# A change to a kernel

A Trainium2 kernel in raw Bass. Each change is traced through the code before it is run; then its result is given, and at the end why.

## The inputs

From the reference program:

~~~python
D_MODEL = 1024
BATCH = 1
SEQ = 512
DEPTH = 1
GRID_W = 64
CTX_LEN = 256
SSD_EXPAND = 2
D_INNER = SSD_EXPAND * D_MODEL
SSD_HEADDIM = 64
SSD_HEADS = D_INNER // SSD_HEADDIM
SSD_GROUPS = 4
SSD_STATE = 128
SSD_CONV = 5
SSD_CHUNK = 128
D_BC = SSD_GROUPS * SSD_STATE
D_XBC = D_INNER + 2 * D_BC
POOL_WINDOWS = (2, 4, 8, 16)
POOL_WIDTH = D_MODEL
POOL_GROUPS = len(POOL_WINDOWS)
POOL_GROUP_DIM = POOL_WIDTH // POOL_GROUPS
IN_SPLITS = (D_INNER, D_INNER + D_XBC, D_INNER + D_XBC + 2 * SSD_HEADS,
             D_INNER + D_XBC + 2 * SSD_HEADS + POOL_WIDTH)
IN_COLS = IN_SPLITS[-1] + 2 * D_MODEL
MOE_GROUPS = 4
MOE_EXPERTS_PER_GROUP = 8
MOE_EXPERTS = MOE_GROUPS * MOE_EXPERTS_PER_GROUP
MOE_TOP_K = 2
D_EXPERT = 512
MOE_BLOCK = 256
DEEPNORM_ALPHA = (2.0 * DEPTH) ** 0.25
DEEPNORM_BETA = (8.0 * DEPTH) ** -0.25
NORM_EPS = 1e-5
HEAD_DIM = 64
ATTN_HEADS = 8
ATTN_WIDTH = ATTN_HEADS * HEAD_DIM
ROPE_DIM = HEAD_DIM // 4
ROPE_THETA = 500000.0
HG_HEADS = 4
def setup_inputs(seed=0):
    out = dict(first_inputs(seed))
    for name, value in second_inputs(seed + 1).items():
        if name != "x":
            out[name + "_2"] = value
    return out
def setup_inputs(seed=0):
    import zlib
    import numpy as np
    out = dict(_drawn_inputs(seed))
    spreads = {}
    factors = {'ctx': 3.192,
     'conv_b': 4.468,
     'd_skip': 3.529,
     'b_router_group': 4.961,
     'b_router_expert': 6.749,
     'ffn1_norm_2': 5.463,
     'mix_norm_2': 3.493,
     'q_norm_2': 8.0,
     'k_norm_2': 8.0,
     'hg_out_norm_2': 7.486,
     'ffn2_norm_2': 7.761}
    for name, (base, spread) in spreads.items():
        noise = np.random.default_rng([zlib.crc32(name.encode()), seed]).standard_normal(out[name].shape)
        drawn = base * np.exp(spread * noise) if base else spread * noise
        out[name] = __import__('jax').numpy.asarray(drawn.astype(out[name].dtype))
    for name, factor in factors.items():
        out[name] = (out[name] * factor).astype(out[name].dtype)
    return out
~~~

## The kernel

This version passes the check below. Parts that the changes do not touch are left out, as marked.

~~~python
from contextlib import ExitStack
import numpy as np
import concourse.bass as bass
from concourse import mybir
F32 = mybir.dt.float32
FR = mybir.dt.float32r
I32 = mybir.dt.int32
U32 = mybir.dt.uint32
ALU = mybir.AluOpType
ACT = mybir.ActivationFunctionType
AX = mybir.AxisListType
ALPHA = 2.0 ** 0.25
# ... lines 13 to 16 left out
NPAIR = 4
NBLK = 32 + NOV
NRAW = 4
NMORE = 5
NHL = 5
# ... lines 22 to 61 left out
class Signal:
    def __init__(self, sem, counted, step=1):
        self.sem, self.counted, self.step = sem, counted, step
        self.n, self.at = 0, {}
    def next(self, key=None):
        self.n += self.step
        if key is not None:
            self.at[key] = self.n
        return self.sem, self.step
    def mark(self, key):
        self.at[key] = self.n
    def when(self, key):
        return self.sem, self.counted.get(key, 1)
    def now(self):
        return self.sem, self.n
class Engine:
    def __init__(self, e):
        self.e, self.passed = e, {}
    def wait_ge(self, sem, value):
        if value > self.passed.get(sem.name, 0):
            self.e.wait_ge(sem, value)
            self.passed[sem.name] = value
class Banks:
    def __init__(self, banks, counted):
        self.banks, self.counted = banks, counted
        self.free = [(i, None, None) for i in range(len(banks))]
        self.of = {}
    def take(self, pe, key):
        i, signal, done = self.free.pop(0)
        if signal is not None:
# ... lines 92 to 94 left out
    def give(self, key, signal, done):
        self.free.append((self.of[key], signal, done))
# ... lines 97 to 114 left out
class Plan:
    def __init__(self, events):
        self.keys = [(key, kind) for what, key, kind in events if what == "take"]
        self.slot, self.before, self.half, self.half_before = [], [], [], []
        self.taken, self.done, self.lends, self.backs = {}, {}, [], []
        self.index = {key: n for n, (key, _kind) in enumerate(self.keys)}
        self.raw_free, self.half_free = [(i, None) for i in range(NRAW)], [(i, None) for i in range(NHL)]
        self.split, self.at = 0, 0
        kinds = [what for what, _k, _r in events]
        held = kinds.index("hold") if "hold" in kinds else len(kinds)
        until_hold = kinds[:held].count("take")
        self.limit = until_hold
        self.slots_now = NRAW
        for e, (what, key, _kind) in enumerate(events):
            if what == "take":
                self.advance()
                self.at += 1
                self.advance()
                self.taken[key] = self.split
            elif what == "done":
                n = self.index[key]
                if self.keys[n][1] == "raw":
                    self.raw_free.append((self.slot[n], n))
                else:
                    self.half_free.append((self.half[n], n))
                self.advance()
                self.done[key] = self.split
            elif what == "hold":
                self.limit = len(self.keys)
                self.advance()
            elif what == "lend":
                self.lends.append(len(self.slot))
                self.slots_now = NRAW + NMORE * (len(self.backs) + 1)
                self.raw_free += [(NRAW + NMORE * len(self.backs) + i, None) for i in range(NMORE)]
                back = [w for w, _k, _r in events].index("back", e)
                self.limit = len([w for w, _k, _r in events[:back] if w == "take"])
            else:
                self.raw_free = [x for x in self.raw_free if x[0] < NRAW]
                self.slots_now = NRAW
                self.limit = until_hold
                self.advance()
                self.backs.append(self.split)
    def advance(self):
        while len(self.slot) < self.limit and self.raw_free:
            slot, before = self.raw_free.pop(0)
            self.slot.append(slot)
            self.before.append(before)
        while self.split < min(len(self.slot), self.at + AHEAD):
            n = self.split
            half, before = None, None
            if self.keys[n][1] != "raw":
                if not self.half_free:
                    break
                half, before = self.half_free.pop(0)
                if self.slot[n] < self.slots_now:
                    self.raw_free.append((self.slot[n], n))
            self.half.append(half)
# ... lines 172 to 178 stand in the diff
        for n in range(6 * len(small)):
# ... lines 180 to 192 stand in the diff
        for name, a in tiles:
            n = len(self.order)
            self.tile_of[(j, name, a)] = n
            if not self.small[j]:
                self.first[n] = len(self.part_of)
                self.part_of += [(n, 0), (n, 1)]
            self.order.append((j, name, a))
        self.group[(kind, j)] = len(self.ends)
        self.ends.append(len(self.part_of))
    def upto(self, kind, j):
        g = self.group[(kind, j)]
        return min(self.ends[g] + AHEAD, self.ends[min(g + 1, len(self.ends) - 1)])
    def raw(self, n):
        return self.slots[self.at[n]]
    def free(self, sp, n):
        if n in self.first:
            sp.wait_ge(*self.w_lo.when(self.first[n] + 1))
        elif n >= 0:
            sp.wait_ge(*self.pe_out.when(("tile", n)))
# ... lines 212 to 223 stand in the diff
        return self.halves[:, i, 0, :], self.halves[:, i, 1, :], self.raw(n)[:, 1024 * p:1024 * p + 1024], n
    def hi(self, act, end):
# ... lines 226 to 232 stand in the diff
            self.hi_made += 1
    def lo(self, dve, end):
        while self.lo_made < end:
            h = self.lo_made
            hi, lo, raw, _n = self.part(h)
            dve.wait_ge(*self.w_hi.when(h))
            self.nc.vector.tensor_tensor(lo, raw, hi.bitcast(F32), ALU.subtract).then_inc(*self.w_lo.next(h))
            self.lo_made += 1
    def split(self, pe, j, name, a, k):
        h = self.first[self.tile_of[(j, name, a // 2)]] + a % 2
        pe.wait_ge(*self.w_lo.when(h))
        hi, lo, _raw, _n = self.part(h)
# ... lines 245 to 251 stand in the diff
        self.kept = kept
        self.pe_out, self.dve_out, self.act_out = pe_out, dve_out, act_out
        self.gathered, self.scattered = gathered, scattered
class Tile:
    def __init__(self, n, key, hi, lo):
        self.n, self.key, self.hi, self.lo = n, key, hi, lo
class Weights:
    def __init__(self, nc, I, source, slots, halves, events, loads, w_hi, w_lo, pe_out):
        self.nc, self.I, self.source, self.slots, self.halves = nc, I, source, slots, halves
        self.loads, self.w_hi, self.w_lo, self.pe_out = loads, w_hi, w_lo, pe_out
        self.events, self.plan = [], Plan(events)
        self.n = self.loaded = self.hi_made = self.lo_made = 0
    def raw(self, slot, shape):
        w = shape[1] * shape[2]
        return self.slots[slot][:, 0:w].rearrange("p (a b) -> p a b", a=shape[1])
    def take(self, pe, *key, kind="split"):
        n = self.n
        self.n += 1
        self.events.append(("take", key, kind))
        slot, half = (self.plan.slot[n], self.plan.half[n]) if self.plan.keys else (0, 0)
        shape = resolve(self.I, key).shape
        w = shape[1] * shape[2]
        if kind == "raw":
            pe.wait_ge(*self.loads[slot].when(n))
            return Tile(n, key, self.raw(slot, shape), None)
        pe.wait_ge(*(self.w_hi if kind == "whole" else self.w_lo).when(n))
        return Tile(n, key, *(self.halves[:, half, j, 0:w].rearrange("p (a b) -> p a b", a=shape[1]) for j in range(2)))
    def done(self, tile):
        self.events.append(("done", tile.key, None))
        self.pe_out.mark(("used", tile.n))
    def lend(self):
        self.events.append(("lend", None, None))
    def take_back(self):
        self.events.append(("back", None, None))
    def hold(self):
        self.events.append(("hold", None, None))
    def number(self):
        plan = Plan(self.events)
        for n, (_key, kind) in enumerate(plan.keys):
            self.loads[plan.slot[n]].next(n)
            if kind != "raw":
                self.w_hi.next(n)
            if kind == "split":
                self.w_lo.next(n)
    def load(self, sp, end):
        plan = self.plan
        while self.loaded < min(end, len(plan.keys)):
            n = self.loaded
            key, slot, before = plan.keys[n][0], plan.slot[n], plan.before[n]
            if before is not None and plan.keys[before][1] == "raw":
                sp.wait_ge(*self.pe_out.when(("used", before)))
            elif before is not None:
                sp.wait_ge(*(self.w_hi if plan.keys[before][1] == "whole" else self.w_lo).when(before))
            source = self.source(key)
            self.nc.sync.dma_start(self.raw(slot, source.shape), source).then_inc(*self.loads[slot].next(n))
            self.loaded += 1
# ... lines 308 to 311 left out
    def views(self, n):
# ... lines 313 to 315 left out
        return self.halves[:, h, 0, 0:w], self.halves[:, h, 1, 0:w], self.slots[self.plan.slot[n]][:, 0:w]
# ... lines 317 to 324 left out
    def hi(self, act, *key, taken=False, itself=False):
        while self.hi_made < (self.upto(key) if itself else self.end(key, taken)):
            n = self.hi_made
            self.hi_made += 1
            if self.plan.keys[n][1] == "raw":
                continue
            hi, _lo, raw = self.views(n)
            act.wait_ge(*self.loads[self.plan.slot[n]].when(n))
            if self.plan.half_before[n] is not None:
                act.wait_ge(*self.pe_out.when(("used", self.plan.half_before[n])))
            self.nc.scalar.activation(hi, raw, ACT.Copy).then_inc(*self.w_hi.next(n))
    def lo(self, dve, *key, taken=False, itself=False):
        while self.lo_made < (self.upto(key) if itself else self.end(key, taken)):
            n = self.lo_made
            self.lo_made += 1
            if self.plan.keys[n][1] != "split":
                continue
            hi, lo, raw = self.views(n)
            dve.wait_ge(*self.w_hi.when(n))
            self.nc.vector.tensor_tensor(lo, raw, hi.bitcast(F32), ALU.subtract).then_inc(*self.w_lo.next(n))
def build(nc, I, outT, counted):
    first = counted is None
# ... lines 347 to 349 left out
    with ctx:
# ... lines 351 to 357 left out
        pe, dve, act, pool, sp = (Engine(e) for e in (nc.tensor, nc.vector, nc.scalar, nc.gpsimd, nc.sync))
        pe_out, dve_out, act_out, pool_out = (signal(n) for n in ("pe_out", "dve_out", "act_out", "pool_out"))
# ... lines 360 to 362 left out
        x_load = [signal(f"x_load{i}", 16) for i in range(8 + NPAIR)]
        x_hi, x_lo = signal("x_hi"), signal("x_lo")
# ... lines 365 to 378 left out
        at = [0]
        def place(name, shape, dt=F32, off=None):
            w = 1
            for x in shape[1:]:
                w *= x
            o_ = at[0] if off is None else off
            w = (w + 7) // 8 * 8
            if off is None:
                at[0] += w
            assert o_ + w <= WORDS, (name, o_ + w)
            return nc.alloc_sbuf_tensor_at(name, shape, dt, offset=base + 4 * o_)
        cur = [0]
        def here(name, shape, dt=F32):
            w = 1
            for x in shape[1:]:
                w *= x
            t_ = place(name, shape, dt, off=cur[0])
            cur[0] += (w + 7) // 8 * 8
            return t_
        def phase(start):
            cur[0] = start
# ... lines 400 to 407 left out
        raw = place("raw", [128, NRAW, 1024])
        HLB = place("HLB", [128, NHL, 2, 1024], FR)
        km = place("km", [128, NKM])
        pc = place("pc", [128, NPC])
        pr = place("pr", [128, NPR])
        HT_AT = at[0]
        HTh = place("HTh", [128, 8, 512], FR)
        HTl = place("HTl", [128, 8, 512], FR)
        mod = place("mod", [128, 48, 2])
        sm = place("sm", [128, 80])
        wk = place("wk", [128, 4, 2])
        gi = place("gi", [128, 4, 8], U32)
        vi = place("vi", [128, 4, 8], U32)
        eidi = place("eidi", [128, NOV + 1], I32)
        ix = place("ix", [128, 2, NBLK], U32)
        ixs = place("ixs", [128, 2, NBLK], U32)
        WROW, WROWS = (place("WROW" + p, [128, NBLK]) for p in ("", "S"))
        eids = place("eids", [128, 32], I32)
        SQ = place("SQ", [128, 512])
        RA = place("RA", [128, 512])
        TMP_AT = at[0]
        TMP = [place(f"tmp{i}", [128, 512]) for i in range(6)]
        DEC = at[0]
        dec = place("dec", [128, 6, 64])
        acs2 = place("acs2", [128, 4, 2, 64])
        acs = acs2[:, :, 0, :]
        src = place("src", [128, 4, 64])
        eacs = place("eacs", [128, 4, 64])
        tw = place("tw", [128, 4, 64])
        etot = place("etot", [128, 4, 64])
        cw = place("cw", [128, 2, 64])
        ats = place("ats", [128, 512], FR)
        oneh = place("oneh", [128, 64, 1], FR)
        DEC_END = at[0]
        W0 = at[0]
        XT = place("XT", [128, 8, 512])
        W1 = at[0]
# ... lines 445 to 459 left out
        CTt = here("CTt", [128, 512])
        Bt = here("Bt", [128, 4, 128])
        CBT = here("CBT", [128, 512])
        XC = here("XC", [128, 2, 512])
        Bc = here("Bc", [128, 2, 128])
        ST = [here(f"ST{d}", [128, 512]) for d in range(2)]
        XCW = here("XCW", [128, 2, 512])
        CA.append(here("CA2", [128, 776]))
        dg = here("dg", [128, 8])
        coef = here("coef", [128, 4, 8])
        FB = [here(f"FB{i}", [128, 512]) for i in range(2)]
        SC = here("SC", [128, 8, 32])
        assert cur[0] <= W0 + 4096 + 8192
        E4 = [[TMP[0], TMP[1]], [TMP[2], TMP[3]]]
        SE = [TMP[2], TMP[3]]
        DG = TMP[2]
        MROW = XCW[:, 0, :]
        TQ = [TMP[4], TMP[5]]
        ZB = [SQ2, RA]
        phase(W1)
        ACC = here("ACC", [128, 8, 512])
        AT = cur[0]
        YL_ = here("YL_", [128, 8, 512], FR)
        YH = here("YH", [128, 8, 512], FR)
        phase(W0)
        UU = [[here(f"U{i}{p}", [128, 4, 256], FR) for p in "hl"] for i in range(2)]
        phase(AT)
        YPh = here("YPh", [128, 8, 512], FR)
        YPl = here("YPl", [128, 8, 512], FR)
        DD = [[here(f"D{i}{p}", [128, 2, 512], FR) for p in "hl"] for i in range(2)]
        EARLY_YZ, SPARE = 6, 3
        phase(AT + 8192)
        YZB = [here(f"YZB{i}", [128, 512]) for i in range(EARLY_YZ)]
        phase(AT + 8192)
        YHs = here("YHs", [128, SPARE, 512], FR)
        YLs = here("YLs", [128, SPARE, 512], FR)
        phase(AT + 8192)
        MGs = here("MGs", [128, 4, 2, 512], FR)
        phase(AT)
        MGt = here("MGt", [128, 4, 2, 512], FR)
        MG = [(MGs if k < 4 else MGt)[:, k % 4, :, :] for k in range(8)]
        phase(W1 + 2048)
        HR = here("HR", [128, 4, 1024])
        rt = here("rt", [128, 5500])
        LGT = here("LGT", [36, 512])
        assert cur[0] <= AT + 8192
        phase(W1)
# ... lines 507 to 525 stand in the diff
        phase(W1)
        FAh = here("FAh", [128, 11, 512], FR)
        FAl = here("FAl", [128, 11, 512], FR)
        phase(W1)
        HV = here("HV", [128, 4, 512])
        MX = here("MX", [128, 8, 512])
        RST = here("RST", [128, 512])
        AT2 = cur[0]
        QT = here("QT", [128, 4, 512])
        KT = here("KT", [128, 4, 512])
        VV = here("VV", [128, 4, 512])
        AL = here("AL", [128, 1280])
        CS = here("CS", [128, 2, 512])
        PT = [here(f"PT{i}", [128, 4, 128]) for i in range(2)]
        MS = [here(f"ms{i}", [128, 8]) for i in range(3)]
        PB = [TMP[0], TMP[1], here("PB2", [128, 512])]
        AL_AT = [0, 128, 384, 768]
        phase(DEC)
        GG, EX, ATT, HGB = (here("hg" + n_, [128, 512])[:, :] for n_ in "abcd")
        RN = here("RN", [128, 512])
        assert cur[0] <= DEC_END
        phase(DEC)
        RC = here("RC", [128, 4, 512])
        assert cur[0] <= DEC_END
        phase(DEC)
        PICK = here("PICK", [128, 512], FR)
        YOh, YOl = (here("YO" + p, [128, 8, 128], FR) for p in "hl")
        assert cur[0] <= DEC_END
        phase(DEC)
        IDR = here("IDR", [128, 384], FR)
        SHIFT = [IDR[:, 128:384], IDR[:, 0:256]]
        ZZ = here("ZZ", [128, 8, 64])
        RR = here("RR", [128, 1024])
        MU_STD = here("MU_STD", [128, 512])
        assert cur[0] <= DEC_END
        QS = [EX, GG]
        QD, KD, KW, FF = TMP[2][:, :], TMP[3][:, :], TMP[4][:, :], TMP[5][:, :]
        KWT = RA[:, :].rearrange("p (t n) -> p t n", t=4)
        REC = SQ[:, :]
        SS = [CS[:, i // 4, (i % 4) * 128:(i % 4 + 1) * 128] for i in range(8)]
        phase(AT2)
        MXh = here("MXh", [128, 8, 512], FR)
        MXl = here("MXl", [128, 8, 512], FR)
        ro = [0]
        def rc(*shape):
            w = 1
            for x in shape:
                w *= x
            v = rt[:, ro[0]:ro[0] + w]
            ro[0] += w
            assert ro[0] <= 5500
# ... lines 577 to 626 left out
        ring = Weights(nc, I, lambda k: resolve(I, k),
                       [raw[:, i, :] for i in range(NRAW)] + [early[:, i, :] for i in range(NMORE)], HLB,
# ... lines 629 to 646 left out
        def pe_modulation(blocks):
# ... lines 648 to 657 left out
            for b in blocks:
                bank = psum.take(pe, ("mrow", b))
                pe.wait_ge(*act_out.when("silu"))
                for a in range(4):
                    w = ring.take(pe, "wada", b, a, kind="raw")
# ... lines 663 to 680 left out
        def pe_start():
# ... lines 682 to 684 left out
            for q in range(FIRST):
                first_tiles.append(ring.take(pe, "wz", q))
# ... lines 687 to 701 left out
        def pe_modulation_later():
            for b in range(4, 12):
                bank = psum.take(pe, ("mrow", b))
                for a in range(4):
                    w = ring.take(pe, "wada", b, a, kind="raw")
# ... lines 707 to 769 left out
        PLACE = {xc: n % 3 for n, xc in enumerate(xc for order in ORDER for _kind, xc in order)}
# ... lines 771 to 780 left out
        def pe_scan(gap):
# ... lines 782 to 828 left out
            for g in range(4):
                made = []
                for kind, xc in ORDER[g]:
# ... lines 832 to 843 left out
                    made.append((kind, xc))
# ... lines 845 to 869 left out
                for step in range(4):
                    cs_ = (step, 3 - step)
                    for d in range(2):
                        bank = psum.take(pe, ("off", g, step, d))
# ... lines 874 to 877 left out
                        mm(bank[:, :], CTt[:, cols(cs_[d])], ST[d][:, :], start=True, stop=True).then_inc(
                            *pe_out.next(("off", g, step, d)))
# ... lines 880 to 890 left out
                    for d in range(2):
                        psum.give(("off", g, step, d), dve_out, ("tq", g, step, d))
# ... lines 893 to 907 left out
                pe_out.mark(("scanned", g))
# ... lines 909 to 917 left out
        def pe_branches(gating):
            pe_out.mark("scan")
# ... lines 920 to 939 left out
            for s_ in range(5):
                if s_ < 4:
                    g = s_
                    U = UU[g % 2]
                    ws = [ring.take(pe, "pm", g, a, kind="whole") for a in range(2)]
# ... lines 945 to 989 left out
            for c in range(8):
# ... lines 991 to 996 left out
                if c == 2:
                    raw_wr = ring.take(pe, "wr", 1, kind="raw")
# ... lines 999 to 1035 left out
        def pe_router():
            def rows(i, q):
                bank = psum.take(pe, ("hr", i, q))
                pe.wait_ge(*dve_out.when("shifts"))
                for k in range(4):
                    for part in (HTh, HTl):
                        pair = bank[:, 256 * (k // 2):256 * (k // 2) + 256]
                        ins = mm(pair, part[:, 4 * q + k, cols(i)], SHIFT[k % 2], start=(k == 0 and part is HTh), stop=False)
# ... lines 1044 to 1089 left out
            pe_out.mark("offset")
# ... lines 1091 to 1114 left out
        def pe_weight_row():
# ... lines 1116 to 1121 left out
            pe_out.mark("routed")
        def first_ranks(p):
            return km[:, KM["ident"] + 64 * (p % 2):KM["ident"] + 64 * (p % 2) + 32]
        def pe_slots():
            bank = psum.take(pe, "slots")
# ... lines 1127 to 1130 left out
            ins.then_inc(*pe_out.next("slots"))
            psum.give("slots", dve_out, "ixs")
# ... lines 1133 to 1139 left out
        def pe_experts(tiles, psum, S, blocks):
            def turn_in(j):
                i = j % 2
                for q in range(1 if tiles.small[j] else 2):
# ... lines 1144 to 1148 left out
                    psum.give(("xg", j, q), S.act_out if tiles.small[j] else S.dve_out, ("xg", j, q))
            def gate_up(j):
                for name in ("eg", "eu"):
                    bank = psum.take(pe, (name, j))
                    for a in range(4):
# ... lines 1154 to 1161 left out
                        S.pe_out.mark(("part", h))
                        if S.kept and j == 0 and name == "eg" and a == 1:
                            pe_weight_row()
                            pe_slots()
                psum.give(("eg", j), S.act_out, ("silu", j))
                psum.give(("eu", j), S.dve_out, ("g", j))
            def small_gate_up(j):
                pe.wait_ge(*S.act_out.when(("xg", j, 0)))
                bank = psum.take(pe, ("gu", j))
                for a in range(2):
                    n0, gate = tiles.whole(pe, j, "eg", a, 4)
                    n1, up = tiles.whole(pe, j, "eu", a, 4)
# ... lines 1174 to 1180 left out
                    ins.then_inc(*S.pe_out.next(("eg" if a == 0 else "eu", j, 3)))
                    S.pe_out.mark(("tile", n0))
                    S.pe_out.mark(("tile", n1))
                psum.give(("gu", j), S.dve_out, ("g", j))
            def turn_mid(j):
                bank = psum.take(pe, ("gt", j))
                pe.wait_ge(*S.dve_out.when(("g", j)))
                for k in range(2 if tiles.small[j] else 4):
                    ins = transpose(bank[:, cols(k)], GT[:, cols(k)], K("ident"))
                ins.then_inc(*S.pe_out.next(("gt", j)))
                psum.give(("gt", j), S.act_out if tiles.small[j] else S.dve_out, ("gt", j))
            def down(j):
                pe.wait_ge(*S.dve_out.when(("gt", j)))
                bs = [psum.take(pe, ("yo", j, n)) for n in range(2)]
                for k in range(4):
# ... lines 1196 to 1201 left out
                    S.pe_out.mark(("part", h))
                for n in range(2):
                    psum.give(("yo", j, n), S.dve_out if S.kept == j else S.act_out, ("yo", j, n))
            def small_down(j):
                pe.wait_ge(*S.act_out.when(("gt", j)))
                bank = psum.take(pe, ("yo", j, 1))
                for a in range(2):
                    n_, w = tiles.whole(pe, j, "ed", a, 2)
                    for kk in range(2):
                        k = 2 * a + kk
                        g = GTs[:, k % 2, 64 * (k // 2):64 * (k // 2) + 64]
# ... lines 1213 to 1215 left out
                    S.pe_out.mark(("tile", n_))
# ... lines 1217 to 1219 left out
            for j in range(len(blocks)):
                (small_gate_up if tiles.small[j] else gate_up)(j)
# ... lines 1222 to 1225 left out
                if j:
                    (small_down if tiles.small[j - 1] else down)(j - 1)
# ... lines 1228 to 1284 left out
        def pe_ffn_first(name, w1, w3, between):
            tiles = [(w_, f) for f in range(2) for w_ in (w1, w3)]
            ws = []
            for n, (w_, f) in enumerate(tiles):
                w = ring.take(pe, w_, f)
                ws.append(w)
# ... lines 1291 to 1303 left out
        def pe_ffn(name, w1, w3, w2, between=None):
# ... lines 1305 to 1307 left out
            for half in range(2):
# ... lines 1309 to 1333 left out
                if half == 0:
                    pe_out.mark(("down", name))
# ... lines 1336 to 1398 left out
        def pe_out_early():
            ws = []
            for c in range(EARLY_OUT):
                w = ring.take(pe, "wo2", c)
                ws.append(w)
# ... lines 1404 to 1471 left out
        def pe_mix():
            pe_out.mark("mix")
# ... lines 1474 to 1517 left out
            pe_out.mark("mixed")
# ... lines 1519 to 1548 left out
        def act_fill():
# ... lines 1550 to 1563 left out
            for s in spilled:
                s.mark("all")
# ... lines 1566 to 1640 left out
        def act_scan(gap):
# ... lines 1642 to 1686 left out
            chunks = [xc for order in ORDER for _kind, xc in order]
            for g in range(4):
                made = []
                for kind, xc in ORDER[g]:
# ... lines 1691 to 1708 left out
                    made.append((kind, xc))
# ... lines 1710 to 1856 left out
        def act_router():
# ... lines 1858 to 1864 left out
            for q in range(2):
# ... lines 1866 to 1871 left out
                if q == 0:
                    act.wait_ge(*dve_out.when("wt"))
                    activation(wt[:, :, 0:5], wt[:, :, 0:5], ACT.Exp).then_inc(*act_out.next("w"))
                    act_out.mark("routed")
# ... lines 1876 to 1880 left out
        def act_experts(tiles, psum, S, blocks):
            def turn_in(j):
                if j:
                    act.wait_ge(*S.pe_out.when(("eu", j - 1, 3)))
                if tiles.small[j]:
# ... lines 1886 to 1895 left out
            def last(j):
# ... lines 1897 to 1899 left out
                if tiles.small[j]:
# ... lines 1901 to 1920 left out
            for j in range(len(blocks)):
                tiles.hi(act, tiles.upto("gu", j))
# ... lines 1923 to 1927 left out
                if tiles.small[j]:
                    act.wait_ge(*S.pe_out.when(("eu", j, 3)))
                    activation(GT[:, 0:256], psum[("gu", j)][:, 0:256], ACT.Silu).then_inc(*S.act_out.next(("silu", j)))
                else:
                    act.wait_ge(*S.pe_out.when(("eg", j, 3)))
                    activation(GT[:, :], psum[("eg", j)][:, :], ACT.Silu).then_inc(*S.act_out.next(("silu", j)))
# ... lines 1934 to 1944 left out
                if tiles.small[j]:
                    activation(GTs, psum[("gt", j)][:, 0:256].rearrange("p (k n) -> p k n", k=2), ACT.Copy).then_inc(
# ... lines 1947 to 2145 left out
        def rest(out, whole, hi, key):
            tensor_tensor(out, whole, hi.bitcast(F32), ALU.subtract).then_inc(*dve_out.next(key))
# ... lines 2148 to 2195 left out
        def dve_start():
            nc.vector.memset(SC[:, :, :], 0.0).then_inc(*dve_out.next("sc0"))
            dve.wait_ge(*params_in.when("pc"))
            def rows(x, j, h, l, moved, key, ks):
                for k in list(ks) + [None]:
                    if k is not None:
                        tensor_scalar(x[:, k, :], x[:, k, :], mod[:, 8 + k, j:j + 1], mod[:, k, j:j + 1], ALU.mult,
                                      ALU.add).then_inc(*dve_out.next((moved, k)))
                    if k != ks[0]:
                        b = ks[-1] if k is None else k - 1
# ... lines 2206 to 2244 left out
        def dve_scan(gap):
# ... lines 2246 to 2314 left out
            chunks = [(kind, xc) for order in ORDER for kind, xc in order]
            for g in range(4):
                made = []
                for kind, xc in ORDER[g]:
# ... lines 2319 to 2324 left out
                    elif m > 2:
                        had, before = chunks[m - 3]
                        if had != "c":
                            dve.wait_ge(*pe_out.when(("turnc", before)))
                        if had != "x":
                            dve.wait_ge(*pool_out.when((had + "t", before % 4)))
# ... lines 2331 to 2342 left out
                    made.append((kind, xc))
# ... lines 2344 to 2378 left out
                for step in range(4):
                    cs_ = (step, 3 - step)
                    if step < 3:
# ... lines 2382 to 2386 left out
                        for d in range(2):
                            dve.wait_ge(*pe_out.when(("off", g, step, d)))
# ... lines 2389 to 2398 left out
                    for d in range(2):
                        dve.wait_ge(*pe_out.when(("off", g, step, d)))
                        if step:
                            dve.wait_ge(*pool_out.when(("y", g, step - 1, d)))
                        tensor_tensor(r8(TQ[d][:, :]), r8(psum[("off", g, step, d)][:, :]),
# ... lines 2404 to 2407 left out
                for h in range(8):
# ... lines 2409 to 2415 left out
                    if g == 3 and h in (3, 5, 7):
                        dve.wait_ge(*pe_out.when(("off", 3, 3, 1)))
# ... lines 2418 to 2420 left out
                dve_out.mark(("y", g))
                dve_out.mark(("scanned", g))
# ... lines 2423 to 2568 left out
        def dve_router():
# ... lines 2570 to 2746 left out
            dve_out.mark("routed")
# ... lines 2748 to 2750 left out
        def dve_slots():
            dve.wait_ge(*pe_out.when("slots"))
            tensor_scalar(ixf, psum["slots"][:, 64:64 + 2 * NBLK].rearrange("p (a n) -> p a n", a=2), 2.0, K("half", 1),
# ... lines 2754 to 2759 left out
        def dve_experts(tiles, psum, S, blocks):
            def turn_in(j):
                if tiles.small[j]:
# ... lines 2763 to 2768 left out
            def last(j):
# ... lines 2770 to 2773 left out
                tiles.free(dve, tiles.last_in[11])
# ... lines 2775 to 2791 left out
            for j in range(len(blocks)):
                tiles.lo(dve, tiles.upto("gu", j))
# ... lines 2794 to 2796 left out
                dve.wait_ge(*S.pe_out.when(("eu", j, 3)))
                if tiles.small[j]:
                    tensor_tensor(GT[:, 0:256], GT[:, 0:256], psum[("gu", j)][:, 256:512], ALU.mult).then_inc(
                        *S.dve_out.next(("g", j)))
                else:
                    tensor_tensor(GT[:, :], GT[:, :], psum[("eu", j)][:, :], ALU.mult).then_inc(*S.dve_out.next(("g", j)))
# ... lines 2803 to 2813 left out
                if not tiles.small[j]:
# ... lines 2815 to 2818 left out
        def dve_combine():
# ... lines 2820 to 2822 left out
            def both(i):
# ... lines 2824 to 2847 left out
            def remainder(t, *ks):
                for k in ks:
# ... lines 2850 to 2853 left out
                    dve_out.mark(("n1", k))
            ring.lo(dve, "f11", 0, itself=True)
            both(0)
            ring.lo(dve, "f13", 0, itself=True)
            both(1)
# ... lines 2859 to 2862 left out
            both(2)
            moe(0, 3)
            both(3)
# ... lines 2866 to 3029 left out
        def dve_mix():
# ... lines 3031 to 3060 left out
            for n in range(34):
# ... lines 3062 to 3075 left out
                if 0 <= n - 1 < 32:
# ... lines 3077 to 3084 left out
                    if m == 0:
                        ring.lo(dve, "w2i", 1, 1)
                        nc.vector.memset(SS[0], 0.0).then_inc(*dve_out.next())
                        for h in range(4):
                            dve_out.mark(("carried", h, 0))
# ... lines 3090 to 3126 left out
        def pool_scan():
            pool.wait_ge(*dve_out.when("sq0"))
            gating = iter(())
            for g in range(4):
# ... lines 3131 to 3155 left out
                pool_out.mark(("scanned", g))
# ... lines 3157 to 3163 left out
        def pool_branches(gating):
# ... lines 3165 to 3228 left out
            pool_out.mark("routed")
        def pool_experts(tiles, S, blocks):
            def gather(j):
                i, b = j % 2, blocks[j][0]
                if j > 1:
                    pool.wait_ge(*S.pe_out.when(("xg", j - 2, 0 if tiles.small[j - 2] else 1)))
                if tiles.small[j]:
# ... lines 3236 to 3243 left out
            def scatter(j):
# ... lines 3245 to 3248 left out
                if tiles.small[j]:
# ... lines 3250 to 3269 left out
            for j in range(len(blocks)):
                if j + 2 < len(blocks):
                    if j + 2 == S.kept:
                        pool.wait_ge(*S.pe_out.when(("xg", j, 0 if tiles.small[j] else 1)))
# ... lines 3274 to 3296 left out
        def pool_mix():
            pool.wait_ge(*pe_out.when("mix"))
            pool.wait_ge(*dve_out.when(("nm", 7)))
            pool.wait_ge(*act_out.when(("nm", 7)))
            nc.gpsimd.dma_start(CS[:, :, :], I["cs"]).then_inc(*tables_in.next("cs"))
            nc.gpsimd.dma_start(AL[:, :], I["al"]).then_inc(*tables_in.next("al"))
            nc.gpsimd.dma_start(RST[:, :], I["rst"]).then_inc(*tables_in.next("rst"))
            for m in range(8):
                n = TMP[2 + m % 2][:, :]
                pool.wait_ge(*dve_out.when(("qkn", m)))
                pool.wait_ge(*tables_in.when("rst"))
                pool.wait_ge(*pool_out.now())
                nc.gpsimd.tensor_tensor(TMP[4][:, :], n, CS[:, 0, :], ALU.mult).then_inc(*pool_out.next(("rot", m)))
                pool.wait_ge(*pool_out.now())
                pool.wait_ge(*dve_out.when(("swap", m)))
                nc.gpsimd.tensor_tensor((QT if m < 4 else KT)[:, m % 4, :], TMP[4][:, :], n, ALU.add).then_inc(
                    *pool_out.next(("qk", m)))
        def gaps(filler, later):
            def gap(n, more=False, between=None):
                if more:
                    next(later, None)
                if between:
                    between()
                for _i in range(n):
                    next(filler, None)
                if more:
                    next(later, None)
            return gap
        nc.sync.dma_start(pc[:, :], I["pc"]).then_inc(*params_in.next("pc"))
        act_start()
        ring.lend()
        pe_start()
        dve_start()
        fillers = pe_fill(), act_fill(), dve_fill()
        laters = pe_modulation_later(), act_modulation_later(), dve_modulation_later()
        gatings = [scan(gaps(filler, later)) for scan, filler, later in
                   zip((pe_scan, act_scan, dve_scan), fillers, laters)]
        gatings.append(pool_scan())
        for filler in fillers + laters:
            for _f in filler:
                pass
        found = {}
        def weights(j, name, a):
            if j < 2:
                w = I[name][j]
            else:
                if j not in found:
# ... lines 3344 to 3356 stand in the diff
        pool_branches(gatings[3])
        ring.load(sp, ring.start_of("f11", 0))
        sp.wait_ge(*w_lo.when(ring.start_of("wo", 7)))
        sp.wait_ge(*w_lo.when(ring.start_of("wr", 0)))
        sp.wait_ge(*pe_out.when(("used", ring.start_of("wr", 1))))
        tiles.load(sp, 2)
        sp.wait_ge(*pe_out.when(("used", ring.start_of("wo", 7))))
        tiles.load(sp, 4)
        sp.wait_ge(*pe_out.when(("square", 1)))
        sp.wait_ge(*act_out.when("std"))
        tiles.load(sp, 5)
        sp.wait_ge(*pe_out.when(("rows", 0)))
        tiles.load(sp, 7)
        sp.wait_ge(*pe_out.when(("rows", 1)))
        tiles.load(sp, 9)
        sp.wait_ge(*pe_out.when("offset"))
        tiles.load(sp, 10)
        pe_router()
        act_router()
        dve_router()
        pool.wait_ge(*dve_out.when("ix"))
        pool.wait_ge(*pe_out.when(("xg", 0, 1)))
        pool.wait_ge(*h2_out.when(("rows", 1)))
        tiles.load(sp, 12)
        sp.wait_ge(*pe_out.when("routed"))
        sp.wait_ge(*act_out.when("routed"))
        S = Signals(pe_out, dve_out, act_out, gathered, scattered, kept=31)
        blocks = [(e, e) for e in range(32)]
        sp.wait_ge(*dve_out.when("ixs"))
        tiles.load(sp)
        pe_experts(tiles, psum, S, blocks)
        act_experts(tiles, psum, S, blocks)
        dve_experts(tiles, psum, S, blocks)
        pool_experts(tiles, S, blocks)
        for s in (pe_out, dve_out, act_out):
            s.mark("experts")
        engines = (pe, dve, act, pool, sp)
        for e in engines:
            e.wait_ge(*dve_out.when("eid"))
        nov = nc.values_load(eidi[0:1, NOV:NOV + 1], min_val=0, max_val=NOV)
        passed = [dict(e.passed) for e in engines]
        with nc.If(nov > 0):
            o_pe, o_dve, o_act, o_hi, o_lo = (signal("o_" + n) for n in ("pe", "dve", "act", "hi", "lo"))
            o_load = [signal(f"o_load{i}", 16) for i in range(2)]
            S = Signals(o_pe, o_dve, o_act, [signal(f"o_gathered{i}", 16) for i in range(2)], signal("o_scattered", 16))
            for e in engines:
                for s in (pe_out, dve_out, act_out):
# ... lines 3404 to 3411 left out
            tiles2 = ExpertTiles(nc, [False] * NOV, theirs, raw_pairs, 3 * NOV * [0, 1], HLB, o_load, o_hi, o_lo, o_pe)
            psum2 = Banks([psum.banks[i] for i, _s, _d in psum.free], counted.get("o_banks", {}))
# ... lines 3414 to 3425 left out
        for i in (0, 1, 4):
            tiles.free(sp, tiles.last_in[i])
        ring.hold()
        ring.load(sp, ring.start_of("f11", 0) + NRAW)
        sp.wait_ge(*pe_out.when(("eu", 31, 3)))
# ... lines 3431 to 3456 left out
        if first:
            ring.number()
        table = {name: s.at for name, s in made.items()}
        table.update(tiles=ring.events, banks=psum.of, o_banks=psum2.of)
        assert first or table == counted, [n for n in table if table[n] != counted[n]]
        return table
def program(nc, arrays, counted):
    aps = {n: nc.dram_tensor("in_" + n, a.shape, F32, kind="ExternalInput").ap() for n, a in arrays.items()}
# ... lines 3465 to 3541 left out
def _lay_out(x):
    a = {k: np.asarray(v) for k, v in x.items()}
# ... lines 3544 to 3557 left out
    r = {
# ... lines 3559 to 3567 left out
        "eg": _parts(a["w_expert_gate"][0]), "eu": _parts(a["w_expert_up"][0]), "ed": _parts(a["w_expert_down"][0]),
# ... lines 3569 to 3573 left out
    r.update(_constants())
    return r
def kernel(**inputs):
# ... lines 3577 to 3582 left out
    r = _run(nc, [{"in_" + k: v for k, v in arrays.items()}], core_ids=[0])
    y = r.results[0]["out_x"]
    return np.ascontiguousarray(y.transpose(2, 1, 0).reshape(1, 512, 1024))
~~~

## The check

Each version is built for the chip and then run in the instruction-level simulator with its race detector on. The run must end, and the outputs must be finite and agree with the reference within bounds. A version can fail by a data race, a semaphore race, a deadlock, NaN or inf, wrong values, a read of memory that it has not written, or a refusal by the build. The simulator fills memory that was never written with NaN and refuses most reads of bytes that still belong to an earlier tile. The race detector takes semaphore waits and drains, with what follows from them, as order. Queue order serves between TensorE's matmuls and transposes, except in the row-tile case below; on another engine it does not order a compute instruction's write after an earlier compute instruction's read, whatever the distance. It also counts as data races, when nothing orders them, two engines on one PSUM bank and 32-partition quadrant, reads included; two matmuls from different row tiles of one tiling mode into one bank and quadrant; and two Pool instructions in which different Q7 cores both read or both write the same 16 partitions, the cores being counted from each operand's start partition. A wait on an engine's compute instruction covers its earlier compute instructions. Most reads of SBUF or PSUM bytes last written under another tensor's name are refused, padding included.

## Change 1, to the kernel above

~~~diff
--- before.py
+++ after.py
@@ -172,7 +172,7 @@
             self.half_before.append(before)
             self.split += 1
 class ExpertTiles:
-    def __init__(self, nc, small, source, slots, at, halves, loads, hi_made, lo_made, pe_out):
+    def __init__(self, nc, small, source, slots, at, halves, loads, hi_made, lo_made, pe_out, whole=None):
         self.nc, self.small, self.source, self.slots, self.halves = nc, small, source, slots, halves
         self.loads, self.w_hi, self.w_lo, self.pe_out = loads, hi_made, lo_made, pe_out
         self.at, self.before, had = at, [], {}
@@ -180,13 +180,13 @@
             self.before.append(had.get(self.at[n], -1))
             had[self.at[n]] = n
         self.last_in = had
+        self.matrices, self.load_of = whole or (lambda n: None), {}
         self.order, self.tile_of, self.first, self.part_of, self.ends, self.group = [], {}, {}, [], [], {}
         self.loaded = self.hi_made = self.lo_made = 0
         n = len(small)
         for j in range(n + 1):
             if j < n:
-                self.add(j, "gu", [("eg", 0), ("eu", 0), ("eg", 1), ("eu", 1)] if small[j]
-                         else [("eg", 0), ("eg", 1), ("eu", 0), ("eu", 1)])
+                self.add(j, "gu", [("eg", 0), ("eg", 1), ("eu", 0), ("eu", 1)])
             if j:
                 self.add(j - 1, "down", [("ed", 0), ("ed", 1)])
     def add(self, j, kind, tiles):
@@ -212,12 +212,22 @@
     def load(self, sp, end=None):
         while self.loaded < (len(self.order) if end is None else end):
             n = self.loaded
+            both = self.matrices(n)
             self.free(sp, self.before[n])
-            source = self.source(*self.order[n])
+            if both is not None:
+                self.free(sp, self.before[n + 1])
+            j, name, a = self.order[n]
+            source = self.source(j, name, a if both is None else None)
             k = source.shape[1]
-            self.nc.sync.dma_start(self.raw(n).rearrange("p (k n) -> p k n", k=k), source).then_inc(
-                *self.loads[self.at[n]].next(n))
-            self.loaded += 1
+            out = self.raw(n) if both is None else both
+            landed = self.loads[self.at[n]]
+            self.nc.sync.dma_start(out.rearrange("p (k n) -> p k n", k=k), source).then_inc(*landed.next(n))
+            if both is not None:
+                landed.mark(n + 1)
+            self.loaded += 1 if both is None else 2
+    def landed(self, n):
+        first = n - 1 if n and self.matrices(n - 1) is not None else n
+        return self.loads[self.at[first]].when(n)
     def part(self, h):
         n, p = self.part_of[h]
         i = h % NHL
@@ -226,7 +236,7 @@
         while self.hi_made < end:
             h = self.hi_made
             hi, _lo, raw, n = self.part(h)
-            act.wait_ge(*self.loads[self.at[n]].when(n))
+            act.wait_ge(*self.landed(n))
             if h >= NHL:
                 act.wait_ge(*self.pe_out.when(("part", h - NHL)))
             self.nc.scalar.activation(hi, raw, ACT.Copy).then_inc(*self.w_hi.next(h))
@@ -245,7 +255,7 @@
         return h, hi.rearrange("p (k n) -> p k n", k=k), lo.rearrange("p (k n) -> p k n", k=k)
     def whole(self, pe, j, name, a, k):
         n = self.tile_of[(j, name, a)]
-        pe.wait_ge(*self.loads[self.at[n]].when(n))
+        pe.wait_ge(*self.landed(n))
         return n, self.raw(n).rearrange("p (k n) -> p k n", k=k)
 class Signals:
     def __init__(self, pe_out, dve_out, act_out, gathered, scattered, kept=None):
@@ -507,19 +517,25 @@
         XGh, XGl = (here("XG" + p, [128, 8, 128], FR) for p in "hl")
         XG = [here(f"XG{i}", [128, 1024]) for i in range(2)]
         YO = [here(f"YO{i}", [128, 1024]) for i in range(2)]
+        MATRIX_AT = {4: cur[0]}
         pairs = [here("pair2", [128, 2048])]
         EARLY_YI = cur[0]
+        pairs.append(here("pair3", [128, 2048]))
+        GTS_AT = cur[0] + 512
         GT = here("GT", [128, 512])
         GTh, GTl = (here("GT" + p, [128, 4, 128], FR) for p in "hl")
-        pairs.append(here("pair3", [128, 2048]))
         assert cur[0] <= AT + 8192
         phase(AT + 8192)
+        MATRIX_AT.update({2: cur[0], 6: HT_AT, 8: HT_AT + 4096, 10: TMP_AT + 1024})
         pairs = [here(f"pair{i}", [128, 2048]) for i in range(2)] + pairs
         XGs = place("XGs", [128, 4, 128], off=W1)[:, :, :]
-        GTs = place("GTs", [128, 2, 128], off=EARLY_YI + 512)[:, :, :]
+        GTs = place("GTs", [128, 2, 128], off=GTS_AT)[:, :, :]
         ht_pairs = [place(f"ht_pair{i}", [128, 2048], off=HT_AT + 2048 * i) for i in range(4)]
         tmp_pair = place("tmp_pair", [128, 2048], off=TMP_AT + 1024)
         dec_pair = place("dec_pair", [128, 2048], off=DEC)
+        assert DEC == TMP_AT + 3072
+        matrix = {i: place(f"matrix{i}", [128, 4096], off=off)[:, :] for i, off in MATRIX_AT.items()}
+        matrix[0] = raw[:, 0:4, :].rearrange("p a b -> p (a b)")
         phase(W1)
         YI = here("YI", [128, 4, 2, 1024])
         assert cur[0] == EARLY_YI
@@ -3344,13 +3360,17 @@
                     sp.wait_ge(*dve_out.when("eids"))
                     found[j] = nc.sync.value_load(eids[0:1, j:j + 1], min_val=0, max_val=31)
                 w = I[name][bass.ds(found[j], 1)].rearrange("e p k n -> p (e k) n")
+            if a is None:
+                return w
             return w[:, 2 * a:2 * a + 2, :] if name == "ed" else w[:, 4 * a:4 * a + 4, :]
-        others_at = [2, 3, 10, 6, 8, 7, 9, 11]
+        others_at = [2, 3, 6, 7, 8, 9, 10, 11]
+        def whole(n):
+            return matrix[at[n]] if 10 <= n < 186 and n % 2 == 0 else None
+        at = [0, 1, 2, 3, 10, 6, 8, 7, 9, 11, *12 * [0, 1, 4, 5, *others_at], *4 * [4, 5, 0, 1, *others_at]]
         raw_pairs = [raw[:, 2 * i:2 * i + 2, :].rearrange("p a b -> p (a b)") for i in range(2)]
         tiles = ExpertTiles(nc, [j > 1 and j % 2 == 0 for j in range(32)], weights,
                             raw_pairs + [p[:, :] for p in pairs + ht_pairs + [tmp_pair, dec_pair]],
-                            [0, 1, *others_at, *12 * [0, 1, 4, 5, *others_at], *4 * [4, 5, 0, 1, *others_at]],
-                            HLB, x_load, x_hi, x_lo, pe_out)
+                            at, HLB, x_load, x_hi, x_lo, pe_out, whole)
         pe_branches(gatings[0])
         act_branches(gatings[1])
         dve_branches(gatings[2])
~~~

### Trace

1. The diff, hunk by hunk.
- `ExpertTiles.__init__` gains `whole=None`, kept as `self.matrices`; `load_of` is an unused dict.
- The order of small experts' gate and up tiles becomes eg0, eg1, eu0, eu1.
- `load` may fetch a two-tile matrix in one DMA into `both`, marking tile n+1 on tile n's semaphore; `landed(n)` returns that wait.
- `hi` (ScalarE) and `whole` (TensorE) wait through `landed`.
- Placement: `pair3` moves directly behind `pair2`, GT/GTh/GTl go after it, GTs uses `GTS_AT`; new tensors `matrix2`, `matrix4`, `matrix6`, `matrix8`, `matrix10` are placed, and `matrix[0]` is a view of `raw`.
- `weights` accepts `a is None`; `others_at` is reordered; `whole(n)` selects even n from 10 to 184; `at` and `whole` are passed in.

2. Slot numbering. The list is raw pairs 0 and 1, then `pair0`..`pair3` as slots 2 to 5, `ht_pair0`..`ht_pair3` as 6 to 9, `tmp_pair` 10, `dec_pair` 11. `at` has 10 + 144 + 48 = 202 entries against 6*32 = 192 tiles. The old list had the same length, so no index runs short. `at[n]` for even n in 10..184 is one of 0, 4, 2, 6, 8, 10, each of which is a key of `matrix`.

3. Does an even n always start one matrix? gu(0) is n = 0..3, gu(1) 4..7, down(0) 8..9, gu(2) 10..13, down(1) 14..15. From there six tiles per expert. With the new order, n = 10, 11 are eg0, eg1 and 12, 13 are eu0, eu1. For the last expert gu(31) is 184..187: 184 is taken as a matrix and 186, 187 singly. The pairs match.

4. Addresses. `matrix4` starts at `pair2`'s start and spans 4096 words, so it covers `pair2` and the moved `pair3`. `matrix2` starts at AT+8192, as `pair0` does, and covers `pair1`. `matrix6` is HT_AT, `matrix8` HT_AT+4096, covering the four `ht_pair` tensors. `matrix10` at TMP_AT+1024 ends at TMP_AT+5120; `dec_pair` begins at DEC = TMP_AT+3072, asserted. GT is 512 words, so `GTS_AT` equals GTh's start, as before. The byte ranges agree and the region total is unchanged.

5. Shapes. eg/eu have 8 k-rows of 512: 4096 words, and `rearrange("p (k n) -> p k n", k=8)` fits. ed has 4 rows of 1024, also 4096. Element order equals the two halves back to back, so tile n+1 is the second 2048 words. The source with `a is None` is the whole `w`. Operands are plain DMA to SBUF, legal.

6. Freeing and deadlock. For n = 10, `free(before[10])` is tile 0 and `before[11]` tile 1. For 12, 13 in slots 4, 5: no previous tile, -1, no wait. For 14: tiles 2, 3. For 16 (slots 6, 7): tiles 5 and 7, from expert 1. For 18 (slots 8, 9): tiles 6 and 8. For 20 (slots 10, 11): tiles 4 and 9. For 22 (slots 0, 1): tiles 10, 11, used by small expert 2, whose inputs 10..13 are already loaded. Each waited tile belongs to work whose inputs were issued before. No cycle appears there. `tiles.load(sp, 12)` starts at loaded = 10 and ends at exactly 12.

7. Semaphores. Could tile 11's wait be met too early? `landed(11)` sees `matrices(10)` non-None and uses `loads[at[10]].when(11)`, and `landed.mark(n + 1)` records the same value as tile 10's DMA. The next DMA on that semaphore is issued only after both tiles' frees. The Trainium skill's DMA page says that only the full 16 means all data landed, and that value is what is waited for. In the tail, `landed(187)` tests `matrices(186)`, which is None since 186 is outside the range, so slot 9's own semaphore serves. This closes.

8. Small expert 2: `n0` = 10 and `n1` = 12 on the first trip, 11 and 13 on the second; each is looked up by `tile_of`, so the changed order does not alter operands. The marks ("tile", n) follow the reads.

9. Names. Who writes each slot, under what name, and under what name is it read? The write is now `out = self.raw(n) if both is None else both`. For n = 10, `both` is `matrix[0]`, a view of `raw`; the slot view `raw_pairs[0]` is also of `raw`. That trip is fine. For n = 12, `both` is `matrix[4]`, the tensor placed as `matrix4`. The reader is `whole`, whose return is `return n, self.raw(n).rearrange(...)`, with `def raw(self, n): return self.slots[self.at[n]]`. `at[12]` is 4 and slot 4 is `pairs[2]`, the tensor named `pair2`. TensorE therefore reads under `pair2` bytes last written under `matrix4`.

10. Is some intermediate write under `pair2` possible? The only printed writer of a slot is `load`, and for n = 12 it writes only `both`. Before n = 12 slot 4 held no tile at all, so `pair2` and `pair3` have not been written by a load. The same applies to n = 14: written as `matrix2`, read in `hi` through `part`, `self.raw(n)[:, 1024 * p:...]`, as `pair0`, whose own last write was tile 2. `lo` on VectorE reads the same view. Slots 6 to 11 are alike (`matrix6` against `ht_pair0`, `matrix10` against `tmp_pair` and `dec_pair`).

11. Is such aliasing tolerated? The check states that most reads of bytes last written under another tensor's name are refused. The two tensors come from separate `place` calls, each with its own `alloc_sbuf_tensor_at` name. On the chip the bytes would be the right ones; in the simulator the read is refused. This is met on every schedule, since expert 2's up projection always reads tile 12.

12. Remaining places. `tiles2` passes no `whole`, so `lambda n: None` keeps its old path. The ends `tiles.last_in[0]`, `[1]`, `[4]` and `[11]` still exist. `pair3` now begins at `EARLY_YI`, just past YI's 8192 words, so it does not overlap YI.

13. Weighing. Ordering, addresses, pairing and semaphore values close. The one fault is certain: data loaded under `matrix4`, `matrix2` and the rest is read through the `pair`, `ht_pair`, `tmp_pair` and `dec_pair` names. Its first occurrence is around tiles 12 to 14, early in the expert loop and before any output is complete. The forecast is a refused read of memory that belongs to another tensor.

Verdict before the run: it reads memory that it has not written, or goes out of bounds (chance of passing: 4 in 100).

### Result

The version read memory that it had not written, or went out of bounds.

~~~text
RuntimeError: Attempt to read data for sbuf tensor pair2_146 (id: 104) accessed memory that's potentially conflicting with
  - matrix4_161 (line 399, 
~~~

## Trying a fix

Step 9 found it: tile 12 lands through `matrix[4]`, and `whole` reads it through slot 4, named `pair2`, as the message reports; its tail is cut. The repair must give slots 2 to 11 the matrix tensors' names, covering both single and whole loads.

~~~diff
--- before.py
+++ after.py
@@ -3370,5 +3370,5 @@
         raw_pairs = [raw[:, 2 * i:2 * i + 2, :].rearrange("p a b -> p (a b)") for i in range(2)]
         tiles = ExpertTiles(nc, [j > 1 and j % 2 == 0 for j in range(32)], weights,
-                            raw_pairs + [p[:, :] for p in pairs + ht_pairs + [tmp_pair, dec_pair]],
+                            raw_pairs + [matrix[i - i % 2][:, 2048 * (i % 2):2048 * (i % 2) + 2048] for i in range(2, 12)],
                             at, HLB, x_load, x_hi, x_lo, pe_out, whole)
         pe_branches(gatings[0])
~~~

Slots 2 to 11 become halves of `matrix2` to `matrix10` at unchanged addresses, so single loads, whole loads and both kinds of reader share a name; slots 0 and 1 already share `raw`. Space and semaphore counts stay the same. The remaining risk is the new slot order near the end: slot 10 now last holds tile 188 instead of 184, and left-out users of its bytes may wait for too little. The moved `pair3` is a smaller risk. Chance of passing: 77 in 100.

The patched version passed the check.

The run confirms that one name for loads and readers satisfies the check, and that the new order of slots, slot 10 included, holds there; it was not run on a chip. Addresses, waits and transfers are unchanged, so the patch corrects only the naming and gives up nothing of the change. It only quiets the check: by the printed code the program does the same on a chip with and without it. The old `pair`, `ht_pair`, `tmp_pair` and `dec_pair` tensors stay placed without a printed reader. The new list `at` also rebinds the counter that `place` uses.

## Why change 1 failed

The deciding rule comes from the check's text: most reads of bytes last written under another tensor's name are refused, even where the addresses agree. Before the change `load` wrote through `self.raw(n)`, the same view that `part` and `whole` read, so the names could not part. By the printed addresses and waits, the read would have fetched the intended weights on a chip, so only the checker objects.

The trace in hindsight. The forecast was right, by the real cause. Step 9 decided it, and step 10 rightly found no load under the reader's name before that. Recounted: 202 entries in `at` against 192 tiles, `gu(31)` at 184 to 187, and `dec_pair` 2048 words into `matrix10`. The patched version keeps the same `at`, `whole` and `landed` code, so its pass supports steps 6 and 7 on frees and semaphore values in the simulator. The patched version keeps the address of `EARLY_YI`, and the check found no fault there.

To carry over. When a change merges several loads into one DMA through a new tensor placed over old buffers, check that every reader's view comes from the tensor that the load writes. Equal addresses and a correct wait do not satisfy this checker.
